# A change to a kernel

A Trainium2 kernel in Tile for eight cores. Each change is traced through the code before it is run; then its result is given, and at the end why.

## The inputs

From the reference program:

~~~python
D_MODEL = 1024
BATCH = 1
SEQ = 1024
DEPTH = 1
CHUNK = 64
EPS = 1e-6
CONV_CH = D_MODEL
CONV_WIDTH = 31
SGU_CH = D_MODEL
SGU_GROUPS = 8
SGU_GROUP_CH = SGU_CH // SGU_GROUPS
SGU_BLOCK = 128
IN_WIDTH = 2 * CONV_CH + 2 * SGU_CH + 2 * D_MODEL
PEER_HEADS = 8
PEER_N_KEYS = 128
PEER_N_EXPERTS = PEER_N_KEYS * PEER_N_KEYS
PEER_TOPK = 16
PEER_D_KEY = 256
PEER_D_HALF = PEER_D_KEY // 2
PEER_TOKEN_BLOCK = 128
kernel_name = "hybrid_conv_sgu_peer_adaln_block"
_drawn_inputs = setup_float32
def setup_float32(seed: int = 0) -> dict:
    key = jax.random.key(0)
    ks = jax.random.split(key, 24)
    f32 = jnp.float32
    L, D = DEPTH, D_MODEL
    def nrm(k, shape, scale):
        return jax.random.normal(k, shape, f32) * scale
    return {
        "x": nrm(ks[0], (BATCH, SEQ, D), 1.0),
        "c": nrm(ks[1], (BATCH, D), 1.0),
        "w_ada": nrm(ks[2], (L, D, 6 * D), 0.5 * D ** -0.5),
        "b_ada": nrm(ks[3], (L, 6 * D), 0.01),
        "g_norm1": 1.0 + nrm(ks[4], (L, D), 0.02),
        "w_in": nrm(ks[5], (L, D, IN_WIDTH), D ** -0.5),
        "conv_dw_w": nrm(ks[6], (L, CONV_WIDTH, CONV_CH), CONV_WIDTH ** -0.5),
        "conv_dw_b": nrm(ks[7], (L, CONV_CH), 0.01),
        "conv_ln_g": 1.0 + nrm(ks[8], (L, CONV_CH), 0.02),
        "conv_ln_b": nrm(ks[9], (L, CONV_CH), 0.01),
        "w_conv_out": nrm(ks[10], (L, CONV_CH, D), CONV_CH ** -0.5),
        "sgu_ln_g": 1.0 + nrm(ks[11], (L, SGU_CH), 0.02),
        "sgu_ln_b": nrm(ks[12], (L, SGU_CH), 0.01),
        "w_spatial": nrm(ks[13], (L, SGU_GROUPS, SGU_BLOCK, SGU_BLOCK), SGU_BLOCK ** -0.5),
        "b_spatial": 1.0 + nrm(ks[14], (L, SGU_GROUPS, SGU_BLOCK), 0.02),
        "w_sgu_out": nrm(ks[15], (L, SGU_CH, D), SGU_CH ** -0.5),
        "w_out": nrm(ks[16], (L, D, D), D ** -0.5),
        "g_norm2": 1.0 + nrm(ks[17], (L, D), 0.02),
        "w_query": nrm(ks[18], (L, D, PEER_HEADS * PEER_D_KEY), D ** -0.5),
        "sub_keys": nrm(ks[19], (L, PEER_HEADS, 2, PEER_N_KEYS, PEER_D_HALF), PEER_D_HALF ** -0.5),
        "expert_u": nrm(ks[20], (L, PEER_N_EXPERTS, D), D ** -0.5),
        "expert_v": nrm(ks[21], (L, PEER_N_EXPERTS, D), 1.0),
        "g_final": 1.0 + nrm(ks[22], (D,), 0.02),
    }
def setup_float32(seed=0):
    import zlib
    import numpy as np
    out = dict(_drawn_inputs(seed))
    spreads = {}
    factors = {'g_norm1': 3.98,
     'conv_dw_b': 64.0,
     'conv_ln_g': 200.0,
     'conv_ln_b': 200.0,
     'sgu_ln_g': 99.017,
     'sgu_ln_b': 200.0,
     'b_spatial': 85.835,
     'g_final': 22.046,
     'g_norm2': 46.895}
    for name, (base, spread) in spreads.items():
        noise = np.random.default_rng([zlib.crc32(name.encode()), seed]).standard_normal(out[name].shape)
        drawn = base * np.exp(spread * noise) if base else spread * noise
        out[name] = jnp.asarray(drawn.astype(out[name].dtype))
    for name, factor in factors.items():
        out[name] = (out[name] * factor).astype(out[name].dtype)
    return out
def setup_inputs():
    return {k: jnp.asarray(v).astype(jnp.bfloat16) for k, v in setup_float32(0).items()}
~~~

## The kernel

This version passes the check below. Parts that the changes do not touch are left out, as marked.

~~~python
from concourse import mybir
import concourse.bass as bass
from concourse.masks import make_identity
from concourse.kernels.custom_comms.mesh import tile_mesh_einops_device
BF = mybir.dt.bfloat16
F32 = mybir.dt.float32
U32 = mybir.dt.uint32
ALU = mybir.AluOpType
ACT = mybir.ActivationFunctionType
AX = mybir.AxisListType
EIGHT = ("core_a", "core_b", "hbm")
GROUPS = [list(range(8))]
EPS = 1e-6
DVE_TAPS = 19
ND = 128
PT = 32
PIECES = ND // PT
GT = 7
GS = 9
SPANS = ((0, 32), (32, 32), (64, 32), (96, 16), (112, 16))
def input_shard_spec():
    return {
        "w_ada": (None, None, EIGHT),
        "b_ada": (None, EIGHT),
        "conv_dw_w": (None, None, EIGHT),
        "conv_dw_b": (None, EIGHT),
        "expert_u": (None, EIGHT, None),
        "expert_v": (None, EIGHT, None),
    }
def kernel(tc, ins, outs):
    nc = tc.nc
    V, S, T = nc.vector, nc.scalar, nc.tensor
    pid = nc.sync.partition_id()
    def a2a(out, in_, pattern):
        tile_mesh_einops_device(tc, out, in_, rearrange=pattern, replica_groups=GROUPS)
    def gather(out, in_, pattern):
        tile_mesh_einops_device(tc, out, in_, repeat=pattern, replica_groups=GROUPS)
    with tc.sbuf_pool(name="sb", bufs=1) as pool, tc.psum_pool(name="ps", bufs=1) as pp, \
            tc.manual_schedule(engines={mybir.EngineType.PE, mybir.EngineType.SP, mybir.EngineType.DVE, mybir.EngineType.Activation, mybir.EngineType.Pool}):
        def t2(shape, dtype=BF, name="t2"):
            return pool.tile(shape, dtype, name=name, tag="t2k", bufs=8)
        def t4(shape, dtype=F32, name="t4"):
            return pool.tile(shape, dtype, name=name, tag="t4k", bufs=4)
        def mm(shape, dtype=F32, name="mm"):
            return pp.tile(shape, dtype, name=name, tag="mm", bufs=6)
        def sm(shape, dtype=F32, name="sm"):
            return pp.tile(shape, dtype, name=name, tag="sm", bufs=2)
        def keep(shape, dtype, name):
            return pool.tile(shape, dtype, name=name)
        ident = keep([128, 128], BF, "ident")
        make_identity(nc, ident[:])
        ones = keep([128, 128], BF, "ones")
        nc.gpsimd.memset(ones[:], 1.0 / 1024)
        onef = keep([128, 128], F32, "onef")
        nc.gpsimd.memset(onef[:], 1.0)
        jiota = keep([128, 128], U32, "jiota")
        nc.gpsimd.iota(jiota[:], pattern=[[1, 128]], base=0, channel_multiplier=0)
        mhalf = keep([128, 4], F32, "mhalf")
        nc.gpsimd.memset(mhalf[:], -0.5)
        def rsqrt(out, in_, scale=1.0):
            n, f = out.shape
            V.tensor_scalar(out=out, in0=in_, scalar1=scale, scalar2=EPS, op0=ALU.mult, op1=ALU.add)
            nc.gpsimd.tensor_tensor(out=out, in0=out, in1=mhalf[0:n, 0:f], op=ALU.pow)
        cr = keep([24, 128], BF, "cr")
        vr = keep([80, 128], BF, "vr")
        issued = []
        DEP = mybir.DependencyInfo(mybir.DependencyClass.Sync, mybir.DependencyReason.DATA)
        def load(out, in_, after=None):
            d = nc.sync.dma_start(out=out, in_=in_)
            if after is not None:
                tc.add_manual_dep(d.ins, after.ins.name, DEP, reason="keep the exchange's path free")
            if len(issued) >= 4:
                tc.add_manual_dep(d.ins, issued[-4].ins.name, DEP, reason="pace the loads")
            issued.append(d)
        def rows(eng, tile_, dst, ap, n):
            eng.dma_start(out=tile_[dst:dst + n, :], in_=ap.rearrange("o (r c) -> (o r) c", c=128))
        rows(nc.sync, cr, 0, ins["c"][:, :], 8)
        rows(S, cr, 8, ins["b_ada"][:, :], 6)
        rows(S, cr, 14, ins["g_norm1"][:, :], 8)
        xt = pool.tile([128, 8, 1024], BF, name="xt", tag="s16a")
        for i in range(4):
            nc.sync.dma_start(out=xt[:, i, :], in_=ins["x"][0, i * 128:(i + 1) * 128, :])
        wada = pool.tile([128, 8, 768], BF, name="wada", tag="wada")
        wav = ins["w_ada"][0].rearrange("(k p) c -> p k c", p=128)
        for q in range(4):
            nc.sync.dma_start(out=wada[:, 2 * q:2 * q + 2, :], in_=wav[:, 2 * q:2 * q + 2, :])
        win = pool.tile([128, 6, 8, 128], BF, name="win", tag="gr0")
        wiv = ins["w_in"][0].rearrange("(k p) (s g c) -> p s k g c", p=128, s=6, g=8)
        def load_win(s_, eng_load):
            eng_load(win[:, s_], wiv[:, s_, :, bass.ds(pid, 1), :].rearrange("p k o c -> p k (o c)"))
        for s_ in (1, 0):
            load_win(s_, lambda o, i: nc.sync.dma_start(out=o, in_=i))
        nc.sync.dma_start(out=vr[0:31, :], in_=ins["conv_dw_w"][0])
        rows(nc.sync, vr, 31, ins["conv_dw_b"][:, :], 1)
        rows(nc.sync, vr, 32, ins["conv_ln_g"][:, :], 8)
        rows(nc.sync, vr, 40, ins["conv_ln_b"][:, :], 8)
        rows(nc.sync, vr, 48, ins["g_norm2"][:, :], 8)
        nc.sync.dma_start(out=vr[56:64, :], in_=ins["g_final"].rearrange("(r c) -> r c", c=128))
        UT = pool.tile([128, 8, 2048], BF, name="UT", tag="s32u")
        sgu = pool.tile([128, 6, 1024], BF, name="sgu", tag="s32q")
# ... lines 101 to 108 left out
        S.activation(out=th[:], in_=vc[:, 0:8], func=ACT.Tanh, scale=0.5)
        cs = keep([128, 8], F32, "cs")
        V.scalar_tensor_tensor(out=cs[:], in0=th[:], scalar=1.0, in1=vc[:, 0:8], op0=ALU.add, op1=ALU.mult)
        c2 = keep([128, 8, 2], BF, "c2")
        V.tensor_scalar(out=c2[:, :, 0], in0=cs[:], scalar1=0.5, scalar2=None, op0=ALU.mult)
        V.scalar_tensor_tensor(out=c2[:, :, 1], in0=cs[:], scalar=0.5, in1=c2[:, :, 0], op0=ALU.mult, op1=ALU.subtract)
        ssq = keep([128, 8], F32, "ssq")
        rr = keep([128, 8], F32, "rr")
        def stats(hf):
            for i in range(4 * hf, 4 * hf + 4):
                junk = UT[:, i, 0:1024]
                if i % 2 == 0:
                    S.activation(out=junk, in_=xt[:, i, :], func=ACT.Square, accum_out=ssq[:, i:i + 1])
                else:
                    V.scalar_tensor_tensor(out=junk, in0=xt[:, i, :], scalar=1.0, in1=xt[:, i, :],
                                           op0=ALU.mult, op1=ALU.mult, accum_out=ssq[:, i:i + 1])
            cl = slice(4 * hf, 4 * hf + 4)
            rsqrt(rr[:, cl], ssq[:, cl], 1.0 / 1024)
        def diag(hf):
            for i in range(4 * hf, 4 * hf + 4):
                if i % 2:
                    S.activation(out=dr[:, i, :], in_=ident[:], func=ACT.Copy, scale=rr[:, i:i + 1])
                else:
                    V.tensor_scalar(out=dr[:, i, :], in0=ident[:], scalar1=rr[:, i:i + 1], scalar2=None, op0=ALU.mult)
        nT = pool.tile([128, 8, 1024], BF, name="nT", tag="s16b")
        def xhat_mm(hf, k):
            ps = mm([128, 512], name="xps")
            for i in range(4):
                T.matmul(ps[:, i * 128:(i + 1) * 128], lhsT=xt[:, 4 * hf + i, k * 128:(k + 1) * 128],
                         rhs=dr[:, 4 * hf + i, :], start=True, stop=True)
            return ps
        def xhat_out(hf, k, ps):
            dst = nT[:, k, hf * 512:(hf + 1) * 512]
            if k % 2 == 0:
                S.activation(out=dst, in_=ps[:], func=ACT.Identity, scale=sc1[:, k:k + 1], bias=modT[:, k:k + 1])
            else:
                V.tensor_scalar(out=dst, in0=ps[:], scalar1=sc1[:, k:k + 1], scalar2=modT[:, k:k + 1],
                                op0=ALU.mult, op1=ALU.add)
        stats(0)
        diag(0)
        early = [xhat_mm(0, k) for k in range(6)]
        mps = sm([128, 2, 6, 2], name="mps")
        for g, ks in ((0, range(6)), (1, range(6, 8))):
            for j in range(6):
                for k in ks:
                    T.matmul(mps[:, g, j, :], lhsT=wada[:, k, j * 128:(j + 1) * 128], rhs=c2[:, k, :],
                             start=(k == ks[0]), stop=(k == ks[-1]))
        modl = keep([128, 6], F32, "modl")
        V.tensor_reduce(out=modl[:], in_=mps[:].rearrange("p g j h -> p j g h"), axis=AX.XY, op=ALU.add)
        modb = keep([128, 6], F32, "modb")
        V.tensor_tensor(out=modb[:], in0=modl[:], in1=vc[:, 8:14], op=ALU.add)
        for i in range(4, 8):
            V.tensor_copy(xt[:, i, 0:6], modb[:])
        for i in range(4, 8):
            load(xt[:, i, :], ins["x"][0, i * 128:(i + 1) * 128, :])
        for s_ in (3, 2):
            load_win(s_, load)
        load(wsr[:], ins["w_spatial"][0].rearrange("g i j -> i g j"))
        load(gB, ins["sgu_ln_g"][0:1, :].partition_broadcast(128))
        load(bB, ins["sgu_ln_b"][0:1, :].partition_broadcast(128))
        load(bsB, ins["b_spatial"].rearrange("o g i -> o (g i)").partition_broadcast(128))
        load(xo, ins["x"][0, bass.ds(pid * 128, 128), :])
        for s_ in (4, 5):
            load_win(s_, load)
        uring = pool.tile([128, 6, 1024], BF, name="uring", tag="wada")
        uraw = []
        def load_u(n):
            for i in range(len(uraw), min(len(uraw) + n, done_u[0] + 6, 16)):
                u_ = uring[:, i % 6, :]
                load(u_, ins["expert_u"][0, i * 128:(i + 1) * 128, :])
                uraw.append(u_)
        done_u = [0]
        def u_transposes(n, pick=lambda i: True):
            for i in range(done_u[0], min(done_u[0] + n, 16)):
                load_u(i + 1 - len(uraw) if i >= len(uraw) else 0)
                ps = sm([128, 8, 128], BF, name="ups")
                for k in range(8):
                    T.transpose(ps[:, k, :], uraw[i][:, k * 128:(k + 1) * 128], ident[:])
                if pick(i):
                    S.activation(out=UT[:, :, i * 128:(i + 1) * 128], in_=ps[:], func=ACT.Copy)
                else:
                    V.tensor_copy(UT[:, :, i * 128:(i + 1) * 128], ps[:])
                done_u[0] += 1
                load_u(1)
        load_u(6)
        wcs = pool.tile([128, 2, 8, 1024], BF, name="wcs", tag="s32w")
        wsv = ins["w_sgu_out"][0].rearrange("(k p) c -> p k c", p=128)
        wcv = ins["w_conv_out"][0].rearrange("(k p) c -> p k c", p=128)
        modT = keep([128, 48], F32, "modT")
        gather(modT[:].rearrange("p (r j) -> p r j", r=8), modb[:], "R p j -> S p R j")
        sc1 = keep([128, 8], F32, "sc1")
        V.scalar_tensor_tensor(out=sc1[:], in0=modT[:, 8:16], scalar=1.0, in1=vc[:, 14:22], op0=ALU.add, op1=ALU.mult)
        g1h = keep([128, 8], F32, "g1h")
        sc2 = keep([128, 8], F32, "sc2")
        zp = t4([128, 30 + 1024], BF, name="zp")
        nc.gpsimd.memset(zp[:, 0:30], 0.0)
        def pT(s_, hf):
            ps = mm([128, 512], name="pps")
            for k in range(8):
                T.matmul(ps[:], lhsT=win[:, s_, k, :], rhs=nT[:, k, hf * 512:(hf + 1) * 512], start=(k == 0), stop=(k == 7))
            return ps
        def zhalf(hf):
            pg = pT(1, hf)
            tg = t2([128, 512], F32, name="tg")
            S.activation(out=tg[:], in_=pg[:], func=ACT.Tanh, scale=0.5)
            pv = pT(0, hf)
            V.scalar_tensor_tensor(out=zp[:, 30 + hf * 512:30 + (hf + 1) * 512], in0=tg[:], scalar=1.0, in1=pv[:],
                                   op0=ALU.add, op1=ALU.mult)
        acc = t4([128, 1024], F32, name="acc")
        first = 31 - DVE_TAPS
        def dve_taps(pairs):
            for hf, k in pairs:
                ah = acc[:, hf * 512:(hf + 1) * 512]
                src = zp[:, k + hf * 512:k + hf * 512 + 512]
                if k == first:
                    V.tensor_scalar(out=ah, in0=src, scalar1=dwh[:, k:k + 1], scalar2=dwb, op0=ALU.mult, op1=ALU.add)
                else:
                    V.scalar_tensor_tensor(out=ah, in0=src, scalar=dwh[:, k:k + 1], in1=ah, op0=ALU.mult, op1=ALU.add)
# ... lines 227 to 235 left out
        V.tensor_scalar(out=dwh[:], in0=vt[:, 0:31], scalar1=0.5, scalar2=None, op0=ALU.mult)
        dwb, lng, lnb, gn2, gfin = vt[:, 31:32], vt[:, 32:40], vt[:, 40:48], vt[:, 48:56], vt[:, 56:64]
# ... lines 238 to 242 left out
        V.tensor_scalar(out=g1h[:], in0=modT[:, 16:24], scalar1=0.5, scalar2=None, op0=ALU.mult)
        V.scalar_tensor_tensor(out=sc2[:], in0=modT[:, 32:40], scalar=1.0, in1=gn2, op0=ALU.add, op1=ALU.mult)
# ... lines 245 to 266 left out
        def conv_mm(hf):
            ps = mm([128, 512], name="cps")
            for k in range(first):
                T.matmul(ps[:], lhsT=dg[:, k, :], rhs=zp[:, k + hf * 512:k + hf * 512 + 512], start=(k == 0), stop=(k == first - 1))
            return ps
        zs = t2([128, 8, 128], name="zs")
        def conv_out(hf, ps):
            V.tensor_tensor(out=zs[:].rearrange("p a b -> p (a b)")[:, hf * 512:(hf + 1) * 512], in0=ps[:],
                            in1=acc[:, hf * 512:(hf + 1) * 512], op=ALU.add)
# ... lines 276 to 285 left out
        V.bn_aggr(out=mv[:], in_=st6[:])
# ... lines 287 to 291 left out
        V.tensor_scalar(out=vh[:], in0=vflat, scalar1=mv[:, 0:1], scalar2=vrs[:], op0=ALU.subtract, op1=ALU.mult)
        V.tensor_tensor(out=vh[:], in0=vh[:], in1=gB, op=ALU.mult)
        vl = t2([128, 1024], name="vl")
        V.tensor_tensor(out=vl[:], in0=vh[:], in1=bB, op=ALU.add)
# ... lines 296 to 299 left out
        S.activation(out=wsT[:], in_=wps[:], func=ACT.Copy)
# ... lines 301 to 304 left out
        S.activation(out=xoT[:], in_=xps[:], func=ACT.Copy)
# ... lines 306 to 309 left out
        gs_ = pool.tile([128, 8, 2, 128], BF, name="gs_", tag="t4k", bufs=4)
# ... lines 311 to 319 left out
        gr = pool.tile([128, 8, 2, 128], BF, name="gr", tag="t4k", bufs=4)
# ... lines 321 to 338 left out
        V.tensor_tensor(out=zq[:, 4:8, :], in0=zr[:, 4:8, :], in1=zr[:, 4:8, :], op=ALU.mult)
        load_u(6)
        wo = pool.tile([128, 8, 1024], BF, name="wo", tag="s16a")
# ... lines 342 to 346 left out
        wq = pool.tile([128, 8, 2048], BF, name="wq", tag="s32q")
# ... lines 348 to 356 left out
        V.scalar_tensor_tensor(out=var[:], in0=mu[:, 0:1], scalar=-1.0, in1=mu[:, 0:1], op0=ALU.mult, op1=ALU.mult)
        V.tensor_tensor(out=var[:], in0=var[:], in1=mu[:, 1:2], op=ALU.add)
        V.tensor_scalar(out=var[:], in0=var[:], scalar1=0.0, scalar2=None, op0=ALU.max)
# ... lines 360 to 362 left out
        V.tensor_scalar(out=dz[:, 0, :], in0=identf[:], scalar1=mu[:, 0:1], scalar2=rs[:], op0=ALU.mult, op1=ALU.mult)
        V.tensor_scalar(out=dz[:, 1, :], in0=identf[:], scalar1=rs[:], scalar2=None, op0=ALU.mult)
        mb = t4([128, 8, 128], F32, name="mb")
        def proj(q, w, src):
            ps = mm([128, 4, 128], name="prj")
            for i in range(4):
                for k in range(8):
                    T.matmul(ps[:, i, :], lhsT=w[:, k, (4 * q + i) * 128:(4 * q + i + 1) * 128], rhs=src[:, k, :],
                             start=(k == 0), stop=(k == 7))
            return ps
# ... lines 373 to 391 left out
        for q in range(2):
            ps = proj(q, wcs[:, 0], z2)
            tm = t2([128, 4, 128], F32, name="tm")
            V.scalar_tensor_tensor(out=tm[:], in0=gr[:, 4 * q:4 * q + 4, 0, :], scalar=1.0, in1=ps[:], op0=ALU.add, op1=ALU.mult)
            V.tensor_tensor(out=mg[:, 4 * q:4 * q + 4, :], in0=tm[:], in1=mb[:, 4 * q:4 * q + 4, :], op=ALU.add)
        for q in range(8):
            load(wq[:, q], wqv[:, q])
        u_transposes(2)
        hT = keep([128, 8, 128], F32, "hT")
        hq = t2([128, 8, 128], name="hq")
        for q in range(2):
            ps = proj(q, wo[:], mg)
            for i in range(4):
                k = 4 * q + i
                V.scalar_tensor_tensor(out=hT[:, k, :], in0=ps[:, i, :], scalar=g1h[:, k:k + 1], in1=xoT[:, k, :],
                                       op0=ALU.mult, op1=ALU.add)
            S.activation(out=hq[:, 4 * q:4 * q + 4, :], in_=hT[:, 4 * q:4 * q + 4, :], func=ACT.Square)
        u_transposes(16, lambda i: i % 2 == 0)
        rps = mm([128, 1], name="rps")
        for k in range(8):
            T.matmul(rps[:], lhsT=hq[:, k, :], rhs=ones[:, 0:1], start=(k == 0), stop=(k == 7))
# ... lines 413 to 415 left out
        rsqrt(r2[:], r2s[:])
        dn = t2([128, 128], F32, name="dn")
        V.tensor_scalar(out=dn[:], in0=identf[:], scalar1=r2[:], scalar2=None, op0=ALU.mult)
        skT = t4([128, 16, 128], BF, name="skT")
        def sk_transposes(q):
            ps = sm([128, 8, 128], BF, name="skps")
            for i in range(8):
                T.transpose(ps[:, i, :], skr[:, 8 * q + i, :], ident[:])
            return ps
        sk0 = sk_transposes(0)
        S.activation(out=skT[:, 0:8, :], in_=sk0[:], func=ACT.Copy)
        nps = mm([128, 128], name="nps")
        T.matmul(nps[:], lhsT=onef[:], rhs=dn[:], start=True, stop=True)
        sk1 = sk_transposes(1)
        n2f = t4([128, 8, 128], F32, name="n2f")
        n2 = t2([128, 8, 128], name="n2")
        for q in range(4):
            kk = slice(2 * q, 2 * q + 2)
            V.tensor_tensor(out=n2f[:, kk, :], in0=hT[:, kk, :], in1=nps[:].unsqueeze(1).to_broadcast([128, 2, 128]), op=ALU.mult)
            for k in (2 * q, 2 * q + 1):
                if k < 6:
                    S.activation(out=n2[:, k, :], in_=n2f[:, k, :], func=ACT.Identity, scale=sc2[:, k:k + 1], bias=modT[:, 24 + k:25 + k])
                else:
                    V.tensor_scalar(out=n2[:, k, :], in0=n2f[:, k, :], scalar1=sc2[:, k:k + 1], scalar2=modT[:, 24 + k:25 + k],
                                    op0=ALU.mult, op1=ALU.add)
        V.tensor_copy(skT[:, 8:16, :], sk1[:])
        n2a = pool.tile([128, 8, 8, 128], BF, name="n2a", tag="s16b")
        gather(n2a[:].rearrange("p r k t -> p r (k t)"), n2[:].rearrange("p k t -> p (k t)"), "R p f -> S p R f")
        key = pool.tile([128, 16, 128], U32, name="key", tag="s16a")
        keyf = key[:].bitcast(F32)
        def scores(q, qT):
            ss = mm([128, 4, 128], name="scps")
            for i in range(4):
                T.matmul(ss[:, i, :], lhsT=qT[:, i, :], rhs=skT[:, 4 * q + i, :], start=True, stop=True)
            V.scalar_tensor_tensor(out=key[:, 4 * q:4 * q + 4, :], in0=ss[:].bitcast(U32), scalar=0xFFFFFF80,
                                   in1=jiota[:].unsqueeze(1).to_broadcast([128, 4, 128]),
                                   op0=ALU.bitwise_and, op1=ALU.bitwise_or)
            cs_ = range(4 * q, 4 * q + 4)
            for c in cs_:
                V.max(out=tv[:, c, 0:8], in_=keyf[:, c, :])
            for c in cs_:
                V.match_replace(out=keyf[:, c, :], in_to_replace=tv[:, c, 0:8], in_values=keyf[:, c, :], imm_value=-3.0e38)
            for c in cs_:
                V.max(out=tv[:, c, 8:16], in_=keyf[:, c, :])
        topk = pool.tile([128, 2400], U32, name="topk", tag="gr0")
        used = [0]
        def carve(a, b, dtype):
            n = a * b
            ap = topk[:, used[0]:used[0] + n]
            used[0] += n
            if dtype != U32:
                ap = ap.bitcast(dtype)
            return ap.rearrange("p (a b) -> p a b", a=a)
        tv = carve(16, 16, F32)
        pend = None
        for q in range(4):
            ps = mm([128, 4, 128], name="qps")
            for i in range(4):
                c = 4 * q + i
                for k in range(8):
                    T.matmul(ps[:, i, :], lhsT=wq[:, k, c * 128:(c + 1) * 128], rhs=n2[:, k, :], start=(k == 0), stop=(k == 7))
            if pend is not None:
                scores(q - 1, pend)
            qT = t2([128, 4, 128], name="qT")
            S.activation(out=qT[:], in_=ps[:], func=ACT.Copy)
            pend = qT
        Vt = pool.tile([128, 16, 1024], BF, name="Vt", tag="s32q")
        vv = ins["expert_v"][0].rearrange("(i p) d -> p i d", p=128)
        for q in range(8):
            load(Vt[:, 2 * q:2 * q + 2, :], vv[:, 2 * q:2 * q + 2, :])
        ga = pool.tile([128, 16, 8, ND], BF, name="ga", tag="s32w")
        def phase_a(st):
            i, th_ = divmod(st, 2)
            ps = mm([128, 4, ND], name="aps")
            for k in range(8):
                T.matmul(ps[:], lhsT=UT[:, k, i * 128:(i + 1) * 128], rhs=n2a[:, 4 * th_:4 * th_ + 4, k, 0:ND],
                         start=(k == 0), stop=(k == 7))
            S.activation(out=ga[:, i, 4 * th_:4 * th_ + 4, :], in_=ps[:], func=ACT.Gelu_apprx_tanh)
        phase_a(0)
        scores(3, pend)
        for st in range(1, GT):
            phase_a(st)
        tvu = tv.bitcast(U32)
        ix = carve(16, 16, U32)
        V.tensor_scalar(out=ix, in0=tvu, scalar1=127, scalar2=None, op0=ALU.bitwise_and)
        val = carve(16, 16, U32)
        V.tensor_scalar(out=val, in0=tvu, scalar1=0xFFFFFF80, scalar2=None, op0=ALU.bitwise_and)
        ixh = carve(8, 16, U32)
        ixv = ix.rearrange("p (h two) j -> p h two j", two=2)
        valv = val.bitcast(F32).rearrange("p (h two) j -> p h two j", two=2)
        V.tensor_scalar(out=ixh, in0=ixv[:, :, 0, :], scalar1=7, scalar2=None, op0=ALU.logical_shift_left)
        cand = carve(8, 50, F32)
        ce = carve(8, 50, U32)
        def candidates(out, first_, second, op):
            off = 0
            for a, nb in ((0, 16), (1, 8), (2, 5), (3, 4), (4, 3)):
                V.tensor_tensor(out=out[:, :, off:off + nb], in0=first_[:, :, a:a + 1].to_broadcast([128, 8, nb]),
                                in1=second[:, :, 0:nb], op=op)
                off += nb
            for a in (5, 6, 7):
                V.tensor_tensor(out=out[:, :, off:off + 2], in0=first_[:, :, a:a + 1].to_broadcast([128, 8, 2]),
                                in1=second[:, :, 0:2], op=op)
                off += 2
            V.tensor_tensor(out=out[:, :, off:off + 8], in0=first_[:, :, 8:16],
                            in1=second[:, :, 0:1].to_broadcast([128, 8, 8]), op=op)
        candidates(cand, valv[:, :, 0, :], valv[:, :, 1, :], ALU.add)
        candidates(ce, ixh, ixv[:, :, 1, :], ALU.bitwise_or)
        m1 = keep([128, 8], F32, "m1")
        V.tensor_scalar(out=m1[:], in0=cand[:, :, 0], scalar1=1.0, scalar2=None, op0=ALU.add)
        V.tensor_tensor(out=cand, in0=cand, in1=m1[:].unsqueeze(2).to_broadcast([128, 8, 50]), op=ALU.subtract)
        V.scalar_tensor_tensor(out=ce, in0=cand.bitcast(U32), scalar=0xFFFFC000, in1=ce,
                               op0=ALU.bitwise_and, op1=ALU.bitwise_or)
        cef = ce.bitcast(F32)
# ... lines 529 to 533 left out
        for h in range(8):
            V.max(out=kv[:, h, 8:16], in_=cef[:, h, :])
        kvu = kv.bitcast(U32)
        d2 = carve(8, 16, U32)
        V.tensor_scalar(out=d2, in0=kvu, scalar1=0xFFFFC000, scalar2=None, op0=ALU.bitwise_and)
        e1 = carve(8, 16, U32)
        V.tensor_scalar(out=e1, in0=kvu, scalar1=0x3F80, scalar2=7, op0=ALU.bitwise_and, op1=ALU.logical_shift_right)
        e2 = carve(8, 16, U32)
        V.tensor_scalar(out=e2, in0=kvu, scalar1=127, scalar2=None, op0=ALU.bitwise_and)
        trio = keep([128, 3, 128], BF, "trio")
        V.tensor_copy(trio[:, 0, :], e1.rearrange("p h j -> p (h j)"))
        V.tensor_copy(trio[:, 1, :], e2.rearrange("p h j -> p (h j)"))
        ex = carve(8, 16, F32)
        S.activation(out=ex, in_=d2.bitcast(F32), func=ACT.Exp, bias=1.0)
        esum = keep([128, 8], F32, "esum")
        V.tensor_reduce(out=esum[:], in_=ex, axis=AX.X, op=ALU.add)
        einv = keep([128, 8], F32, "einv")
        V.reciprocal(einv[:], esum[:])
        V.tensor_tensor(out=trio[:, 2, :].rearrange("p (h j) -> p h j", h=8), in0=ex,
                        in1=einv[:].unsqueeze(2).to_broadcast([128, 8, 16]), op=ALU.mult)
        iot = t2([128, 128, 8], name="iot")
        nc.gpsimd.iota(iot[:], pattern=[[1, 128], [0, 8]], base=0, channel_multiplier=0, allow_small_or_imprecise_dtypes=True)
        for st in range(GT, GS):
            phase_a(st)
        tps = sm([128, 3, 128], BF, name="tps")
        for i in range(3):
            T.transpose(tps[:, i, :], trio[:, i, :], ident[:])
        triT = keep([128, 3, 128], BF, "triT")
        V.tensor_copy(triT[:], tps[:])
        gt_early = pool.tile([128, 2, 8, 16, PT], BF, name="gt_early", tag="gr0")
        Gr, Gsend = [gt_early[:, 0], gt_early[:, 1]], []
        def send_g(p, dst):
            a2a(dst.rearrange("p r i t -> p r (i t)"), Gsend[p][:].rearrange("p (s i) t -> p s (i t)", s=8), "R p S f -> S p R f")
        def one_hots(ch):
            t0 = ch * 8
            oa = t2([128, 128, 8], name="oa")
            ob = t2([128, 128, 8], name="ob")
            def bc(r):
                return triT[:, r, t0:t0 + 8].unsqueeze(1).to_broadcast([128, 128, 8])
            V.tensor_tensor(out=oa[:], in0=iot[:], in1=bc(0), op=ALU.is_equal)
            V.tensor_tensor(out=ob[:], in0=iot[:], in1=bc(1), op=ALU.is_equal)
            V.tensor_tensor(out=ob[:], in0=ob[:], in1=bc(2), op=ALU.mult)
            return oa, ob
        def gate_chunk(ch, oa, ob):
            p, c0 = divmod(ch, PT // 8)
            if c0 == 0:
                Gsend.append(pool.tile([128, 128, PT], BF, name="Gs", tag="wada" if p % 2 else "s16a"))
            for q in range(2):
                ps = mm([128, 4, 128], name="gps")
                for t in range(4):
                    T.matmul(ps[:, t, :], lhsT=ob[:, :, q * 4 + t], rhs=oa[:, :, q * 4 + t], start=True, stop=True)
                l0 = c0 * 8 + q * 4
                S.activation(out=Gsend[p][:, :, l0:l0 + 4], in_=ps[:].rearrange("p t j -> p j t"), func=ACT.Copy)
            if c0 == PT // 8 - 1 and p < 2:
                send_g(p, Gr[p])
        def gate_mult(p, i):
            t0, n = SPANS[p]
            V.tensor_tensor(out=ga[:, i, :, t0:t0 + n], in0=ga[:, i, :, t0:t0 + n],
                            in1=Gr[t0 // PT][:, :, i, t0 % PT:t0 % PT + n], op=ALU.mult)
        NCH = ND // 8
        oh = {}
        for ch in range(2):
            oh[ch] = one_hots(ch)
        for st in range(GS, 32):
            phase_a(st)
            ch = st - GS - 1
            if 0 <= ch < NCH:
                gate_chunk(ch, *oh.pop(ch))
                if ch + 2 < NCH:
                    oh[ch + 2] = one_hots(ch + 2)
            if ch >= NCH:
                for i in range(2 * (ch - NCH), 2 * (ch - NCH) + 2):
                    gate_mult(0, i)
        post = pool.tile([128, 16384], BF, name="post", tag="s32u")
        for p in range(2, PIECES):
            Gr.append(post[:, (p - 2) * 4096:(p - 1) * 4096].rearrange("p (r i t) -> p r i t", r=8, i=16))
            send_g(p, Gr[p])
        done_m = 2 * (32 - GS - 1 - NCH)
        for i in range(done_m, 16):
            gate_mult(0, i)
        fin_state = {}
        def receive(p, half):
            t0, n = SPANS[p]
            yr = t2([128, 8, 4, n], name="yr")
            a2a(yr[:].rearrange("p r k t -> p r (k t)"), ysend(p, half).rearrange("p s k t -> p s (k t)"), "R p S f -> S p R f")
            if half == 0:
                fin_state[p] = (pool.tile([128, 8, PT], BF, name="hg", bufs=2)[:, :, 0:n], pool.tile([128, 8, PT], BF, name="fq", bufs=2)[:, :, 0:n])
            hg, fq = fin_state[p]
            ks = slice(4 * half, 4 * half + 4)
            bc = [128, 4, n]
            ysum = pool.tile([128, 4, PT], F32, name="ysum", bufs=2)[:, :, 0:n]
            if p == len(SPANS) - 1 and half:
                rp = mm(bc, name="rp")
                for r in range(8):
                    T.matmul(rp[:], lhsT=ident[:], rhs=yr[:, r], start=(r == 0), stop=(r == 7))
                src = rp[:]
            else:
                V.tensor_reduce(out=ysum, in_=yr[:].rearrange("p r k t -> p k t r"), axis=AX.X, op=ALU.add)
                src = ysum
            V.tensor_tensor(out=ysum, in0=src, in1=modT[:, 40 + 4 * half:44 + 4 * half].unsqueeze(2).to_broadcast(bc), op=ALU.mult)
            V.tensor_tensor(out=ysum, in0=ysum, in1=hT[:, ks, t0:t0 + n], op=ALU.add)
            S.activation(out=fq[:, ks, :], in_=ysum, func=ACT.Square)
            V.tensor_tensor(out=hg[:, ks, :], in0=ysum, in1=gfin[:, ks].unsqueeze(2).to_broadcast(bc), op=ALU.mult)
        def ysend(p, half):
            t0, n = SPANS[p]
            o = 8192 + t0 * 64 + half * 32 * n
            return post[:, o:o + 32 * n].rearrange("p (s k t) -> p s k t", s=8, k=4)
        def norm(p):
            hg, fq = fin_state[p]
            n = SPANS[p][1]
            fps = sm([n, 1], name="fps")
            for k in range(8):
                T.matmul(fps[:], lhsT=fq[:, k, :], rhs=ones[:, 0:1], start=(k == 0), stop=(k == 7))
            fs = pool.tile([PT, 1], F32, name="fs", bufs=2)[0:n]
            V.tensor_copy(fs, fps[:])
            fr = pool.tile([PT, 1], F32, name="fr", bufs=2)[0:n]
            rsqrt(fr, fs)
            ops_ = sm([n, 8, 128], BF, name="ops_")
            for k in range(8):
                T.transpose(ops_[:, k, :], hg[:, k, :], ident[:])
            fin_state[p] = (ops_, fr)
        def finish(p):
            ops_, fr = fin_state[p]
            t0, n = SPANS[p]
            fin = t2([PT, 1024], name="fin")[0:n]
            V.tensor_scalar(out=fin[:, 0:640], in0=ops_[:, 0:5, :].rearrange("p k d -> p (k d)"), scalar1=fr, scalar2=None, op0=ALU.mult)
            S.activation(out=fin[:, 640:1024], in_=ops_[:, 5:8, :].rearrange("p k d -> p (k d)"), func=ACT.Copy, scale=fr)
            fa = pool.tile([PT, 8, 1024], BF, name="fa", tag="s16b")[0:n]
            gather(fa, fin, "R p f -> S p R f")
            nc.sync.dma_start(out=outs[0][0].rearrange("(r t) d -> t r d", r=8)[t0:t0 + n], in_=fa)
        NP = len(SPANS)
        for p, (t0, n) in enumerate(SPANS):
            for k in range(8):
                ps = mm([128, 8, n], name="yps")
                for i in range(16):
                    T.matmul(ps[:], lhsT=Vt[:, i, k * 128:(k + 1) * 128], rhs=ga[:, i, :, t0:t0 + n], start=(i == 0), stop=(i == 15))
                S.activation(out=ysend(p, k // 4)[:, :, k % 4, :], in_=ps[:], func=ACT.Copy)
                if k == 0 and p + 1 < NP:
                    for i in range(16):
                        gate_mult(p + 1, i)
                late = 3 if n < PT else 0
                if p and k == 1 + late:
                    norm(p - 1)
                if p and k == 2 + late:
                    finish(p - 1)
                if k % 4 == 3:
                    receive(p, k // 4)
        norm(NP - 1)
        finish(NP - 1)
~~~

## The check

Each version is built for the chip and then run in the instruction-level simulator with its race detector on. The run must end, and the outputs must be finite and agree with the reference within bounds. A version can fail by a data race, a semaphore race, a deadlock, NaN or inf, wrong values, a read of memory that it has not written, or a refusal by the build. The simulator fills memory that was never written with NaN and refuses most reads of bytes that still belong to an earlier tile. Tile gives a tile its slot at its first write; tiles of one tag take their slots in the order in which the code first writes them, while other ready work may be reordered; a deadlock over slots is found when the kernel is built.

## Change 1, to the kernel above

~~~diff
--- before.py
+++ after.py
@@ -12,20 +12,19 @@
 GROUPS = [list(range(8))]
 EPS = 1e-6
 DVE_TAPS = 19
-ND = 128
+ND = 96
+NS = 32
+STEPS = 32
 PT = 32
-PIECES = ND // PT
 GT = 7
 GS = 9
-SPANS = ((0, 32), (32, 32), (64, 32), (96, 16), (112, 16))
+SPANS = ((0, 32), (32, 32), (64, 32), (96, 32))
 def input_shard_spec():
     return {
         "w_ada": (None, None, EIGHT),
         "b_ada": (None, EIGHT),
         "conv_dw_w": (None, None, EIGHT),
         "conv_dw_b": (None, EIGHT),
-        "expert_u": (None, EIGHT, None),
-        "expert_v": (None, EIGHT, None),
     }
 def kernel(tc, ins, outs):
     nc = tc.nc
@@ -51,6 +50,8 @@
         make_identity(nc, ident[:])
         ones = keep([128, 128], BF, "ones")
         nc.gpsimd.memset(ones[:], 1.0 / 1024)
+        zero = keep([128, 128], BF, "zero")
+        nc.gpsimd.memset(zero[:], 0.0)
         onef = keep([128, 128], F32, "onef")
         nc.gpsimd.memset(onef[:], 1.0)
         jiota = keep([128, 128], U32, "jiota")
@@ -172,10 +173,11 @@
             load_win(s_, load)
         uring = pool.tile([128, 6, 1024], BF, name="uring", tag="wada")
         uraw = []
+        euv = ins["expert_u"].rearrange("o (r i p) d -> (o r) i p d", r=8, p=128)
         def load_u(n):
             for i in range(len(uraw), min(len(uraw) + n, done_u[0] + 6, 16)):
                 u_ = uring[:, i % 6, :]
-                load(u_, ins["expert_u"][0, i * 128:(i + 1) * 128, :])
+                load(u_, euv[bass.ds(pid, 1), i].rearrange("o p d -> (o p) d"))
                 uraw.append(u_)
         done_u = [0]
         def u_transposes(n, pick=lambda i: True):
@@ -439,8 +441,10 @@
                     V.tensor_scalar(out=n2[:, k, :], in0=n2f[:, k, :], scalar1=sc2[:, k:k + 1], scalar2=modT[:, 24 + k:25 + k],
                                     op0=ALU.mult, op1=ALU.add)
         V.tensor_copy(skT[:, 8:16, :], sk1[:])
-        n2a = pool.tile([128, 8, 8, 128], BF, name="n2a", tag="s16b")
-        gather(n2a[:].rearrange("p r k t -> p r (k t)"), n2[:].rearrange("p k t -> p (k t)"), "R p f -> S p R f")
+        n2a = pool.tile([128, 8, 8, ND], BF, name="n2a", tag="s16b")
+        gather(n2a[:], n2[:, :, 0:ND], "R p k t -> S p R k t")
+        n2x = t2([128, 8, 4, NS], name="n2x")
+        nc.gpsimd.tensor_copy(n2x[:], n2[:, :, ND:128].unsqueeze(2).to_broadcast([128, 8, 4, NS]))
         key = pool.tile([128, 16, 128], U32, name="key", tag="s16a")
         keyf = key[:].bitcast(F32)
         def scores(q, qT):
@@ -480,9 +484,9 @@
             S.activation(out=qT[:], in_=ps[:], func=ACT.Copy)
             pend = qT
         Vt = pool.tile([128, 16, 1024], BF, name="Vt", tag="s32q")
-        vv = ins["expert_v"][0].rearrange("(i p) d -> p i d", p=128)
+        vv = ins["expert_v"].rearrange("o (r i p) d -> p (o r) i d", r=8, p=128)
         for q in range(8):
-            load(Vt[:, 2 * q:2 * q + 2, :], vv[:, 2 * q:2 * q + 2, :])
+            load(Vt[:, 2 * q:2 * q + 2, :], vv[:, bass.ds(pid, 1), 2 * q:2 * q + 2, :].rearrange("p o i d -> p (o i) d"))
         ga = pool.tile([128, 16, 8, ND], BF, name="ga", tag="s32w")
         def phase_a(st):
             i, th_ = divmod(st, 2)
@@ -493,8 +497,14 @@
             S.activation(out=ga[:, i, 4 * th_:4 * th_ + 4, :], in_=ps[:], func=ACT.Gelu_apprx_tanh)
         phase_a(0)
         scores(3, pend)
+        n2r = t2([128, 8, 128], name="n2r")
         for st in range(1, GT):
             phase_a(st)
+            if st in (2, 3):
+                ps = mm([128, 4, 128], name="nrp")
+                for i in range(4):
+                    T.matmul(ps[:, i, :], lhsT=n2x[:, 4 * (st - 2) + i].rearrange("p j t -> p (j t)"), rhs=ident[:], start=True, stop=True)
+                S.activation(out=n2r[:, 4 * (st - 2):4 * (st - 2) + 4, :], in_=ps[:], func=ACT.Copy)
         tvu = tv.bitcast(U32)
         ix = carve(16, 16, U32)
         V.tensor_scalar(out=ix, in0=tvu, scalar1=127, scalar2=None, op0=ALU.bitwise_and)
@@ -551,6 +561,14 @@
         V.reciprocal(einv[:], esum[:])
         V.tensor_tensor(out=trio[:, 2, :].rearrange("p (h j) -> p h j", h=8), in0=ex,
                         in1=einv[:].unsqueeze(2).to_broadcast([128, 8, 16]), op=ALU.mult)
+        pick = keep([128, 4, 128], BF, "pick")
+        nc.gpsimd.memset(pick[:], 0.0)
+        for j in range(4):
+            nc.gpsimd.tensor_copy(pick[:, j, j * NS:(j + 1) * NS], ident[:, ND:128])
+        sel = keep([128, NS], BF, "sel")
+        nc.gpsimd.tensor_copy(sel[:], ident[:, 0:NS])
+        for j in range(1, 4):
+            nc.gpsimd.tensor_tensor(out=sel[:], in0=sel[:], in1=ident[:, j * NS:(j + 1) * NS], op=ALU.add)
         iot = t2([128, 128, 8], name="iot")
         nc.gpsimd.iota(iot[:], pattern=[[1, 128], [0, 8]], base=0, channel_multiplier=0, allow_small_or_imprecise_dtypes=True)
         for st in range(GT, GS):
@@ -559,6 +577,14 @@
         for i in range(3):
             T.transpose(tps[:, i, :], trio[:, i, :], ident[:])
         triT = keep([128, 3, 128], BF, "triT")
+        sxp = mm([128, 3, STEPS], name="sxp")
+        for j in range(4):
+            T.matmul(sxp[:], lhsT=pick[:, j, :], rhs=trio[:].rearrange("p r (s j) -> p r s j", j=4)[:, :, :, j],
+                     start=(j == 0), stop=(j == 3))
+        sx = keep([128, 3, STEPS], F32, "sx")
+        V.tensor_copy(sx[:], sxp[:])
+        sidx = keep([128, STEPS], U32, "sidx")
+        V.scalar_tensor_tensor(out=sidx[:], in0=sx[:, 0, :], scalar=128.0, in1=sx[:, 1, :], op0=ALU.mult, op1=ALU.add)
         V.tensor_copy(triT[:], tps[:])
         gt_early = pool.tile([128, 2, 8, 16, PT], BF, name="gt_early", tag="gr0")
         Gr, Gsend = [gt_early[:, 0], gt_early[:, 1]], []
@@ -577,7 +603,7 @@
         def gate_chunk(ch, oa, ob):
             p, c0 = divmod(ch, PT // 8)
             if c0 == 0:
-                Gsend.append(pool.tile([128, 128, PT], BF, name="Gs", tag="wada" if p % 2 else "s16a"))
+                Gsend.append(pool.tile([128, 128, PT], BF, name="Gs", tag="s16a" if p % 2 else "wada"))
             for q in range(2):
                 ps = mm([128, 4, 128], name="gps")
                 for t in range(4):
@@ -590,7 +616,35 @@
             t0, n = SPANS[p]
             V.tensor_tensor(out=ga[:, i, :, t0:t0 + n], in0=ga[:, i, :, t0:t0 + n],
                             in1=Gr[t0 // PT][:, :, i, t0 % PT:t0 % PT + n], op=ALU.mult)
+        def fetch(dst, table, st):
+            nc.gpsimd.indirect_dma_start(out=dst, out_offset=None, in_=ins[table][0],
+                                         in_offset=bass.IndirectOffsetOnAxis(ap=sidx[:, st:st + 1], axis=0))
+        urows, nxt = {}, [0, 0, 0]
+        dots = keep([128, STEPS], F32, "dots")
+        hs = keep([128, STEPS], F32, "hs")
+        hsel = keep([128, STEPS, NS], BF, "hsel")
+        def fetch_u(n):
+            for st in range(nxt[0], min(nxt[0] + n, STEPS)):
+                if st % 2 == 0:
+                    t_ = t4([128, 2, 1024], BF, name="urow")
+                    urows[st], urows[st + 1] = t_[:, 0], t_[:, 1]
+                fetch(urows[st], "expert_u", st)
+                nxt[0] += 1
+        def dot(n):
+            for st in range(nxt[1], min(nxt[1] + n, STEPS)):
+                r_ = urows.pop(st)
+                V.scalar_tensor_tensor(out=r_, in0=r_, scalar=1.0, in1=n2r[:].rearrange("p k c -> p (k c)"),
+                                       op0=ALU.mult, op1=ALU.mult, accum_out=dots[:, st:st + 1])
+                nxt[1] += 1
+                if st % 4 == 3:
+                    g = slice(st - 3, st + 1)
+                    S.activation(out=hs[:, g], in_=dots[:, g], func=ACT.Gelu_apprx_tanh)
+                    V.tensor_tensor(out=hs[:, g], in0=hs[:, g], in1=sx[:, 2, g], op=ALU.mult)
+                    V.tensor_tensor(out=hsel[:, g, :], in0=sel[:].unsqueeze(1).to_broadcast([128, 4, NS]),
+                                    in1=hs[:, g].unsqueeze(2).to_broadcast([128, 4, NS]), op=ALU.mult)
+                fetch_u(1)
         NCH = ND // 8
+        fetch_u(8)
         oh = {}
         for ch in range(2):
             oh[ch] = one_hots(ch)
@@ -601,16 +655,30 @@
                 gate_chunk(ch, *oh.pop(ch))
                 if ch + 2 < NCH:
                     oh[ch + 2] = one_hots(ch + 2)
+                if ch % 2:
+                    dot(1)
             if ch >= NCH:
-                for i in range(2 * (ch - NCH), 2 * (ch - NCH) + 2):
-                    gate_mult(0, i)
+                dot(1)
+                gate_mult(0, ch - NCH)
         post = pool.tile([128, 16384], BF, name="post", tag="s32u")
-        for p in range(2, PIECES):
-            Gr.append(post[:, (p - 2) * 4096:(p - 1) * 4096].rearrange("p (r i t) -> p r i t", r=8, i=16))
-            send_g(p, Gr[p])
-        done_m = 2 * (32 - GS - 1 - NCH)
-        for i in range(done_m, 16):
+        Gr.append(post[:, 0:4096].rearrange("p (r i t) -> p r i t", r=8, i=16))
+        send_g(2, Gr[2])
+        for i in range(32 - GS - 1 - NCH, 16):
             gate_mult(0, i)
+        vbuf = pool.tile([128, 8, 1024], BF, name="vbuf", tag="s16a")
+        def fetch_v(n):
+            for st in range(nxt[2], min(nxt[2] + n, STEPS)):
+                fetch(vbuf[:, st % 8, :], "expert_v", st)
+                nxt[2] += 1
+        fetch_v(8)
+        yx = sm([128, 8, NS], name="yx")
+        def sparse_v(c):
+            if c == 0:
+                T.matmul(yx[:], lhsT=zero[:], rhs=Vt[:, 0, 0:8 * NS], start=True, stop=False, skip_group_check=True)
+            for st in range(4 * c, 4 * c + 4):
+                for k in range(8):
+                    T.matmul(yx[:, k, :], lhsT=vbuf[:, st % 8, k * 128:(k + 1) * 128], rhs=hsel[:, st, :],
+                             start=False, stop=(st == STEPS - 1), skip_group_check=True)
         fin_state = {}
         def receive(p, half):
             t0, n = SPANS[p]
@@ -622,21 +690,15 @@
             ks = slice(4 * half, 4 * half + 4)
             bc = [128, 4, n]
             ysum = pool.tile([128, 4, PT], F32, name="ysum", bufs=2)[:, :, 0:n]
-            if p == len(SPANS) - 1 and half:
-                rp = mm(bc, name="rp")
-                for r in range(8):
-                    T.matmul(rp[:], lhsT=ident[:], rhs=yr[:, r], start=(r == 0), stop=(r == 7))
-                src = rp[:]
-            else:
-                V.tensor_reduce(out=ysum, in_=yr[:].rearrange("p r k t -> p k t r"), axis=AX.X, op=ALU.add)
-                src = ysum
+            V.tensor_reduce(out=ysum, in_=yr[:].rearrange("p r k t -> p k t r"), axis=AX.X, op=ALU.add)
+            src = ysum
             V.tensor_tensor(out=ysum, in0=src, in1=modT[:, 40 + 4 * half:44 + 4 * half].unsqueeze(2).to_broadcast(bc), op=ALU.mult)
             V.tensor_tensor(out=ysum, in0=ysum, in1=hT[:, ks, t0:t0 + n], op=ALU.add)
             S.activation(out=fq[:, ks, :], in_=ysum, func=ACT.Square)
             V.tensor_tensor(out=hg[:, ks, :], in0=ysum, in1=gfin[:, ks].unsqueeze(2).to_broadcast(bc), op=ALU.mult)
         def ysend(p, half):
             t0, n = SPANS[p]
-            o = 8192 + t0 * 64 + half * 32 * n
+            o = 4096 + t0 * 64 + half * 32 * n
             return post[:, o:o + 32 * n].rearrange("p (s k t) -> p s k t", s=8, k=4)
         def norm(p):
             hg, fq = fin_state[p]
@@ -661,22 +723,45 @@
             fa = pool.tile([PT, 8, 1024], BF, name="fa", tag="s16b")[0:n]
             gather(fa, fin, "R p f -> S p R f")
             nc.sync.dma_start(out=outs[0][0].rearrange("(r t) d -> t r d", r=8)[t0:t0 + n], in_=fa)
-        NP = len(SPANS)
-        for p, (t0, n) in enumerate(SPANS):
+        def receive_sparse(p):
+            t0, n = SPANS[p]
+            hg = pool.tile([128, 8, PT], BF, name="hg", bufs=2)
+            fq = pool.tile([128, 8, PT], BF, name="fq", bufs=2)
+            fin_state[p] = (hg, fq)
+            bc = [128, 8, n]
+            xs = t2(bc, F32, name="xs")
+            V.tensor_tensor(out=xs[:], in0=yx[:], in1=modT[:, 40:48].unsqueeze(2).to_broadcast(bc), op=ALU.mult)
+            V.tensor_tensor(out=xs[:], in0=xs[:], in1=hT[:, :, t0:t0 + n], op=ALU.add)
+            S.activation(out=fq[:], in_=xs[:], func=ACT.Square)
+            V.tensor_tensor(out=hg[:], in0=xs[:], in1=gfin.unsqueeze(2).to_broadcast(bc), op=ALU.mult)
+        NP = len(SPANS) - 1
+        todo = 0
+        for p, (t0, n) in enumerate(SPANS[:NP]):
             for k in range(8):
                 ps = mm([128, 8, n], name="yps")
                 for i in range(16):
                     T.matmul(ps[:], lhsT=Vt[:, i, k * 128:(k + 1) * 128], rhs=ga[:, i, :, t0:t0 + n], start=(i == 0), stop=(i == 15))
                 S.activation(out=ysend(p, k // 4)[:, :, k % 4, :], in_=ps[:], func=ACT.Copy)
-                if k == 0 and p + 1 < NP:
-                    for i in range(16):
-                        gate_mult(p + 1, i)
-                late = 3 if n < PT else 0
-                if p and k == 1 + late:
+                if p + 1 < NP:
+                    gate_mult(p + 1, 2 * k)
+                    gate_mult(p + 1, 2 * k + 1)
+                dot(2 if k < 3 else 1)
+                if p and k == 1:
                     norm(p - 1)
-                if p and k == 2 + late:
+                if p and k == 2:
                     finish(p - 1)
                 if k % 4 == 3:
                     receive(p, k // 4)
+                if (8 * p + k) % 2 and 8 * p + k >= 9:
+                    sparse_v(todo)
+                    fetch_v(4)
+                    todo += 1
+        while todo < STEPS // 4:
+            sparse_v(todo)
+            fetch_v(4)
+            todo += 1
         norm(NP - 1)
+        receive_sparse(NP)
         finish(NP - 1)
+        norm(NP)
+        finish(NP)
~~~

### Trace

1. Hunks in order.
- Constants: `ND` 128→96, `NS = STEPS = 32`, four spans; both expert tables lose their sharding.
- `zero`: new 256-byte tile.
- `load_u` and `Vt`: the core's rows are cut from the whole table with `pid`.
- `n2a` shrinks to [128,8,8,96]; `n2x` and `n2r` join tag t2k; two `nrp` tiles join tag mm.
- `pick`, `sel`, `sxp`, `sx`, `sidx` are new.
- `Gs` swaps tags wada and s16a.
- Indirect fetches into `urow` (t4k) and `vbuf` (s16a); `dots`, `hs`, `hsel`; the accumulator `yx` in tag sm.
- `ysend` base 8192→4096; the one-off PE reduction in `receive` goes; `receive_sparse` is added and the tail reordered.

2. Do the dense rows still match? The shard was rows r*2048 onward; `"o (r i p) d -> (o r) i p d"` with r=8, p=128 gives i=16 and the same rows. `load` issues on SP, and `pid` comes from `nc.sync`, so the register belongs to that engine. `Vt` uses the same split, with p first. The merges `(o p)` and `(o i)` have o=1. Values agree.

3. Is the sparse index right? `pick[k,j,m]` is 1 for k = 96+(m-32j) inside block j, so `sxp[32j+t, r, s] = trio[96+t, r, 4s+j]`. Four matmuls accumulate with start at j=0. The output [128,3,32] fp32 is 384 bytes, one bank. Indices up to 127 are exact in BF, and e1*128+e2 is at most 16383, exact in fp32. The 4*32 slots per token cover 8 heads by 16. `sidx` is written by DVE before any `fetch` reads it, and the table view is the whole [16384,1024].

4. Does `n2r` carry the same tokens in the same partitions? `n2x` repeats tokens 96..127 four times along j; the matmul with `ident` gives row (j,t), column c of chunk k. Both `nrp` groups (st=2, st=3) fill k=0..7 before the first `dot`. `n2x` is written on Pool from SBUF, which is legal there.

5. Is the sum over experts right? `sel[p,t]` is 1 where p mod 32 = t, so `hsel[:, st, :]` routes each gated gelu to its token, and the matmul over 128 partitions adds the four j. `yx` is [128,8,32] fp32, 1024 bytes in one bank. The Trainium skill's PSUM page says a `first_mm` clears the whole bank's bits on the quadrants the matmul writes, and that later matmuls without it add where the bit is set. One matmul by `zero` covers all 256 columns with start=True, and all 256 others use start=False. So no later group clears bits. `Vt` is loaded and finite, so the seed is 0. The seed's output is 3-D and its rhs a flat 256 columns; the counts agree.

6. Does `yx` starve tag sm (two slots)? `norm(0)` at p=1, k=1 takes `fps` and `ops_`; `yx` is first written after, at 8p+k=9, in the slot `fps` left after `V.tensor_copy(fs, fps[:])`. `finish(0)` frees `ops_`. `norm(1)` takes `fps`, frees it, then takes `ops_`. `norm(2)` does likewise; `receive_sparse` then reads `yx`, `finish(2)` frees the other slot, and `norm(3)` has both. From a free pool this never needs a third slot.

7. Tag t2k, eight slots: `iot`, `n2r` and two `oa`/`ob` pairs make six. Later `yr`, `fin` and `xs` come and go. Enough.

8. s16a order: `key`, `Gs` p=1, `vbuf`; wada: `uring`, `Gs` p=0, `Gs` p=2. `vbuf` follows `send_g(1)`, and `Gs` p=2 follows `send_g(0)`; both sends are issued at their chunk's end. 8192 bytes fit wada's 12288.

9. `urow` in t4k: 4 slots of two rows. `fetch_u(8)` fills st 0..7 once `skT` is done with, after `scores(3)`. `dot(0)` asks for row 8, a new tile needing rows 0 and 1 both finished, so Pool waits for dot 1. Chunks 1,3,..,11 do dots 0..5; chunks 12..21 do 6..15 with `gate_mult(0, 0..9)`; the remaining range starts at 32-9-1-12 = 10. Good.

10. At p=0: k=0..2 do dots 16..21, k=3 does dot 22. That asks for row 30, whose slot is held by rows 22 and 23, and dot 23 comes at k=4. Between them stands `receive(0, 0)`, whose `tensor_reduce` on DVE waits for its a2a. Should the exchange issue on Pool behind fetch 30, a cycle closes: Pool waits for dot 23, dot 23 stands behind the reduce, and the reduce waits for Pool. Which queue `tile_mesh_einops_device` uses is not printed. It stays an open risk, not a finding.

11. `vbuf` reuse: `sparse_v` runs at 8p+k = 9,11,..,23, eight times, and `fetch_v(4)` overwrites the four rows just used, a tracked write after read. Dots end with st 31 at p=1, k=2 (27,28 at k=0, 29,30 at k=1). So `sparse_v(0)` to `sparse_v(7)` find their `hsel` groups. DVE's wait for ACT's gelu, e.g. dot 27, follows copies whose `ga` inputs were multiplied during p=0.

12. `ysend` for p=2 ends at 4096+96*64 = 10240, clear of `Gr[2]` at 0..4095 and inside 16384. Each dense span gets all 16 `gate_mult` by k=7 of the previous one.

13. Space: the new keeps come to about 4.2 KiB; the full total cannot be formed with lines left out. Operands: `V.tensor_tensor` in `receive_sparse` has one PSUM input; Pool touches none. The `dot` form with `accum_out` has an fp32 accumulator and equal-offset in-place output.

14. Tail: `receive_sparse(3)` takes `hg`/`fq` slots freed by span 1, and `norm(3)` reads full 32 columns. Output rows 96..127 are written by `finish(3)`.

15. Weighing: arithmetic, indices, PSUM bits and slots close on printed lines. The riskiest new access is fetch 30 against `receive(0, 0)`; its cycle needs an unseen queue choice. For the values, the riskiest is `yx`, closed by the `zero` matmul with `start=True`. The forecast is a pass, with a deadlock as the main alternative.

Verdict before the run: it passes the check (chance of passing: 60 in 100).

### Result

The version deadlocked.

~~~text
concourse.bass_interp.DeadlockException: Deadlock detected!
Tile urow_2393 (needed by I-2396, InstDMACopy from kernel.py::620) is waiting for a slot of tag 't4k' of pool 'sb' (bufs=4); all of that tag's slots are held by urow_2220, urow_2303, urow_2332, urow_2364.
If the tiles on a line above must be live at the same time, raise bufs= for their tag or give some of them another tag.
Core 0, ins I-2399, InstRemoteDMABroadcastHostgenTriggerAnt from custom_comms/mesh.py::135 deadlocked waiting for instruction I-2396, InstDMACopy from kernel.py::620 to start in instruction I-2399
Core 0, ins I-2400, InstRegisterAlu from custom_comms/mesh.py::135 deadlocked waiting for instruction I-2399, InstRemoteDMABroadcastHostgenTriggerAnt from custom_comms/mesh.py::135 to start in instruction I-2400
Core 0, ins I-2402, InstRemoteDMABroadcastHostgenTriggerAnt from custom_comms/mesh.py::144 deadlocked waiting for instruction I-2399, InstRemoteDMABroadcastHostgenTriggerAnt from custom_comms/mesh.py::135 to complete in instruction I-2402
Core 0, ins I-2402, InstRemoteDMABroadcastHostgenTriggerAnt from custom_comms/mesh.py::144 deadlocked waiting for instruction I-2400, InstRegisterAlu from custom_comms/mesh.py::135 to start in instruction I-2402
Core 0, ins I-2403, InstRemoteWaitInc from custom_comms/mesh.py::156 deadlocked waiting for instruction I-2402, InstRemoteDMABroadcastHostgenTriggerAnt from custom_comms/mesh.py::144 to complete in instruction I-2403
Core 0, ins I-2403, InstRemoteWaitInc from custom_comms/mesh.py::156 deadlocked waiting for instruction I-2399, InstRemoteDMABroadcastHostgenTriggerAnt from custom_comms/mesh.py::135 to start in instruction I-2403
Core 0, ins I-2407, InstTensorReduce from kernel.py::693 deadlocked waiting for instruction I-2403, InstRemoteWaitInc from custom_comms/mesh.py::156 to complete in instruction I-2407
[cut]
~~~

## Trying a fix

Step 10 found this fault. I-2396 is its fetch of row 30, with all four t4k slots held; I-2399 is the exchange's trigger on Pool, and I-2407 the reduce ahead of dot 23. The fix must issue a pair's fetches only after both old rows' dots.

~~~diff
--- before.py
+++ after.py
@@ -643,5 +643,6 @@
                     V.tensor_tensor(out=hsel[:, g, :], in0=sel[:].unsqueeze(1).to_broadcast([128, 4, NS]),
                                     in1=hs[:, g].unsqueeze(2).to_broadcast([128, 4, NS]), op=ALU.mult)
-                fetch_u(1)
+                if st % 2:
+                    fetch_u(2)
         NCH = ND // 8
         fetch_u(8)
~~~

After dot 23 the patched code requests rows 30 and 31, so receive(0, 0) precedes them on Pool. Every pair now waits only for dots already written, and the first request, after dot 1, brings rows 8 and 9; all 32 rows are covered. Slots and space are unchanged. The remaining risk is a fault hidden behind the deadlock, in the indirect fetches, the yx accumulation or the tail, none of which a completed run has tested yet. Chance of passing: 82 in 100.

The patched version passed the check.

The run confirms that asking for rows in pairs removes the cycle and that the other parts pass the check behind it; it was not run on a chip. The patch cures the fault. An even row's request moves back by one dot, where it already waited for that dot. "The fix must issue a pair's fetches only after both old rows' dots" is too strong: dot 23 before `receive(0, 0)` also breaks this cycle.

## Why change 1 failed

The rule is that an instruction waiting for a slot holds back what stands behind it on its engine. It comes from `manual_schedule`, which lists Pool and DVE, so both keep code order. If the slot's release stands behind a read of something that the held instructions deliver, the order closes on itself.

Before the change there were no `urow` fetches on Pool and no dots on DVE. `load` sends the expert rows through SP, so an exchange had no slot wait of this kind in front of it.

On a chip. The build stops while the instructions are being ordered, so no program exists and nothing reaches a chip.

The trace in hindsight. Step 10 traced this cycle, then set it aside: "It stays an open risk, not a finding." Step 15 then forecast a pass and counted the slots among what closes "on printed lines", which was false for tag t4k. That the exchange might issue elsewhere than behind Pool's fetch was left unchecked. The Trainium skill's GPSIMD Engine Reference says that GPSIMD can issue the instruction that triggers a collective, and `manual_schedule` lists Pool; both spoke for the cycle, though neither settled it.

Step 9 recorded that after dot 0 Pool waits for dot 1, but of the pairs only step 10's was tested against an exchange between its dots. The `send_g` calls between dots 0 and 1 and between dots 2 and 3 are harmless in the printed code, because no DVE instruction before the second dot reads what they deliver.

Step 13's figure is slightly high: the new `keep` shapes total 4160 bytes, about 4.1 KiB. The patched version leaves those sizes as they were.

To carry over. When, under a `manual_schedule` that lists Pool and the consuming engine, a slot-limited prefetch is issued on Pool once per row but its slot frees only after two rows, check each point where the consumer stops between the two: an exchange that queues behind the fetch, and whose result the consuming engine reads before the second row, closes a cycle.
